# A change to a kernel

A Trainium2 kernel in raw Bass. Each change is traced through the code before it is run; then its result is given, and at the end why.

## The inputs

From the reference program:

~~~python
D_MODEL = 1024
BATCH = 1
SEQ = 1024
DEPTH = 1
N_META = 16
HEAD_DIM = 64
ATTN_HEADS = 8
ATTN_WIDTH = ATTN_HEADS * HEAD_DIM
CONV_WIDTH = D_MODEL - ATTN_WIDTH
CONV_GROUPS = CONV_WIDTH // HEAD_DIM
CONV_K = 3
BLOCK_Q = 128
N_EXPERT_GROUPS = 4
EXPERTS_PER_GROUP = 8
N_EXPERTS = N_EXPERT_GROUPS * EXPERTS_PER_GROUP
TOP_K = 2
D_EXPERT = 512
EXPERT_BLOCK = 128
EPS = 1e-6
MASK_VALUE = -1e30
SPLIT_SIZES = (ATTN_WIDTH, ATTN_WIDTH, ATTN_WIDTH, ATTN_HEADS, CONV_WIDTH, CONV_WIDTH, CONV_WIDTH)
PROJ_COLS = sum(SPLIT_SIZES)
SPLIT_POINTS = tuple(int(p) for p in np.cumsum(SPLIT_SIZES)[:-1])
kernel_name = "hymba_fox_shortconv_hiermoe_block"
_drawn_inputs = setup_inputs
def setup_inputs(seed: int = 0) -> dict:
    key = jax.random.key(seed)
    ks = jax.random.split(key, 20)
    def nrm(k, shape, scale):
        return jax.random.normal(k, shape, jnp.float32) * scale
    return {
        "x": nrm(ks[0], (BATCH, SEQ, D_MODEL), 1.0),
        "meta_tokens": nrm(ks[1], (N_META, D_MODEL), 1.0),
        "norm_mix_g": 1.0 + nrm(ks[2], (DEPTH, D_MODEL), 0.02),
        "w_in": nrm(ks[3], (DEPTH, D_MODEL, PROJ_COLS), D_MODEL ** -0.5),
        "b_forget": jax.random.uniform(ks[4], (DEPTH, ATTN_HEADS), jnp.float32, 1.0, 5.0),
        "q_norm_g": 1.0 + nrm(ks[5], (DEPTH, HEAD_DIM), 0.02),
        "k_norm_g": 1.0 + nrm(ks[6], (DEPTH, HEAD_DIM), 0.02),
        "conv_w": nrm(ks[7], (DEPTH, CONV_K, CONV_WIDTH), CONV_K ** -0.5),
        "attn_out_g": 1.0 + nrm(ks[8], (DEPTH, ATTN_WIDTH), 0.02),
        "conv_out_g": 1.0 + nrm(ks[9], (DEPTH, CONV_WIDTH), 0.02),
        "w_out": nrm(ks[10], (DEPTH, D_MODEL, D_MODEL), D_MODEL ** -0.5),
        "norm_ffn_g": 1.0 + nrm(ks[11], (DEPTH, D_MODEL), 0.02),
        "w_router_group": nrm(ks[12], (DEPTH, D_MODEL, N_EXPERT_GROUPS), D_MODEL ** -0.5),
        "b_router_group": nrm(ks[13], (DEPTH, N_EXPERT_GROUPS), 0.01),
        "w_router_expert": nrm(ks[14], (DEPTH, D_MODEL, N_EXPERTS), D_MODEL ** -0.5),
        "b_router_expert": nrm(ks[15], (DEPTH, N_EXPERTS), 0.01),
        "w_gate": nrm(ks[16], (DEPTH, N_EXPERTS, D_MODEL, D_EXPERT), D_MODEL ** -0.5),
        "w_up": nrm(ks[17], (DEPTH, N_EXPERTS, D_MODEL, D_EXPERT), D_MODEL ** -0.5),
        "w_down": nrm(ks[18], (DEPTH, N_EXPERTS, D_EXPERT, D_MODEL), D_EXPERT ** -0.5),
    }
def setup_inputs(seed=0):
    import zlib
    import numpy as np
    out = dict(_drawn_inputs(seed))
    spreads = {}
    factors = {'q_norm_g': 3.452,
     'k_norm_g': 3.147,
     'attn_out_g': 3.227,
     'conv_out_g': 3.105,
     'norm_ffn_g': 2.898,
     'b_router_group': 6.689,
     'b_router_expert': 5.342}
    for name, (base, spread) in spreads.items():
        noise = np.random.default_rng([zlib.crc32(name.encode()), seed]).standard_normal(out[name].shape)
        drawn = base * np.exp(spread * noise) if base else spread * noise
        out[name] = __import__('jax').numpy.asarray(drawn.astype(out[name].dtype))
    for name, factor in factors.items():
        out[name] = (out[name] * factor).astype(out[name].dtype)
    return out
~~~

## The kernel

This version passes the check below. Parts that the changes do not touch are left out, as marked.

~~~python
import concourse.bass as bass
from concourse import mybir
from contextlib import ExitStack
F32 = mybir.dt.float32
BF16 = mybir.dt.bfloat16
I32 = mybir.dt.int32
U32 = mybir.dt.uint32
F32R = mybir.dt.float32r
ALU = mybir.AluOpType
ACT = mybir.ActivationFunctionType
AX = mybir.AxisListType
P = 128
D = 1024
KT = D // P
T = 1024
NT = T // P
# ... lines 17 to 19 left out
HD = 64
AW = H * HD
# ... lines 22 to 27 left out
NE = 32
# ... lines 29 to 33 left out
MAX_OVER = 2 * T // P - 1
COLS = NE + MAX_OVER + 11
LAST = NE + MAX_OVER + 3
HALF = 64
FIXED = 2
NOWHERE = 1 << 20
WC = 8 + NE
STEPS = T // P
TABC = STEPS * NE
TABW = TABC + 8
DEAL, RUN = 16, P // 16
VC = AW // 2
CT_AT, V_FIRST = 3, 5
HH = H // 2
# ... lines 48 to 50 left out
BASE = 16512
class Plan:
    def __init__(self, nc, at, end):
        self.nc, self.at, self.end = nc, at, end
    def __call__(self, name, shape, dt=F32):
        n = 1
        for s in shape[1:]:
            n *= s
        size = n * (2 if dt == BF16 else 4)
        t = self.nc.alloc_sbuf_tensor_at(name, list(shape), dt, offset=self.at)
        self.at += -(-size // 32) * 32
        assert self.at <= self.end, (name, self.at, self.end)
        return t
# ... lines 64 to 77 left out
R7, R6 = NT - 1, NT - 2
# ... lines 79 to 134 left out
def build(nc, x, meta, g_mix, w_in, b_forget, gq, gk, conv_w, g_attn, g_conv, w_out, g_ffn,
          w_rg, b_rg, w_re, b_re, w_gate, w_up, w_down, out):
    ctx = ExitStack()
    with ctx:
        def sem(name):
            return ctx.enter_context(nc.semaphore(name))
        top = BASE + 212864
        small = Plan(nc, BASE, BASE + 24000)
# ... lines 143 to 178 left out
        gratio = small("gratio", [P, 1])
        gden = small("gden", [P, 1])
        rk2 = small("rk2", [P, 2, NE])
        rank = small("rank", [P, 2])
        over7 = small("over7", [P, 2, 7])
# ... lines 184 to 191 stand in the diff
        bexp = small("bexp", [P, COLS], I32)
        plan = small("plan", [P, 3], I32)
        idxg = small("idxg", [P, 2], I32)
        idxs = small("idxs", [P, 2], I32)
        A0 = small.at
# ... lines 197 to 201 left out
        p.at = x_at + 4 * KT * AW
        conv_at = p.at
        conv = p("conv", [P, CT, T])
        v_at = p.at
# ... lines 206 to 212 left out
        p.at = qT_at + 66560
# ... lines 214 to 262 left out
        zx = Plan(nc, conv_at, v_at)("zx", [P, NT, D // 2])
        Z0, K0, Q0, VB = CT + 1, CT + 3, CT + 5, CT + 6
        head_chunk = {("K", 0): K0, ("K", 1): K0 + 1, ("Q", 0): Q0, ("Q", 1): VB + 1}
        n_chunks = CT + 8
# ... lines 267 to 276 stand in the diff
        u2 = a_("u2", [P, D])
        u2Th = a_("u2Th", [P, KT, P], F32R)
        u2Tl = a_("u2Tl", [P, KT, P], F32R)
        gffn_b = a_("gffn_b", [P, D])
        woh = a_("woh", [P, CT, D], F32R)
        wol = a_("wol", [P, CT, D], F32R)
        probs = a_("probs", [P, 2, 2, KEYS])
        metas = a_("metas", [P, H, META])
        metamin = a_("metamin", [P, H])
        pT_odd = a_("pT_odd", [P, 2 * (NT + 1) * P])
        lgc = a_("lgc", [WC, P])
# ... lines 288 to 295 stand in the diff
        aT = Plan(nc, b_.at, v_at)("aT", [P, CT, P])
# ... lines 297 to 299 left out
        oc = Plan(nc, conv_at, v_at - 4 * 2 * D)
# ... lines 301 to 314 left out
        rowf = oc("rowf", [1, COLS])
        odd = oc("odd", [1, COLS // 2, 2])
        is_small = oc("is_small", [1, COLS])
# ... lines 318 to 320 left out
        w_ = Plan(nc, v_at, top)
        wg = w_("wg", [P, 2, KT, F])
        wu = w_("wu", [P, 2, KT, F])
        wd = w_("wd", [P, 2, FT, D])
        raw = {"g": wg, "u": wu, "d": wd}
# ... lines 326 to 332 stand in the diff
        xh2, xh1 = f_("xh_second", [P, KT, P], F32R), f_("xh_first", [P, KT, P], F32R)
        xl2, xl1 = f_("xl_second", [P, KT, P], F32R), f_("xl_first", [P, KT, P], F32R)
        xh, xl = [xh1, xh2], [xl1, xl2]
        ha = Plan(nc, f_.at, conv_at)("ha", [P, FT, HALF])
# ... lines 337 to 349 stand in the diff
        def buf(job, width, rows=P):
            at = 3 * 512 * side(job)
# ... lines 352 to 363 stand in the diff
        gmix_in = sem("gmix_in")
# ... lines 365 to 382 left out
        pool_step = sem("pool_step")
# ... lines 384 to 424 left out
        rows_out = sem("u2_rows_out")
        h1_out = sem("h1_rows_out")
# ... lines 427 to 429 left out
        slot_ready = sem("slot_ready")
        slots_clear = sem("slot_table_clear")
        slots_out = sem("slots_out")
        table_in = sem("table_in")
        blocks_ready = sem("block_columns_ready")
        codes_ready = sem("expert_codes_ready")
        first_rows_in = sem("first_rows_in")
        routing_operands = sem("routing_operands_ready")
        gate_exp = sem("gate_exp")
# ... lines 439 to 441 left out
        xg_in = [sem("xg_in_0"), sem("xg_in_1")]
# ... lines 443 to 447 left out
        done_with = {m: [sem(f"done_with_{m}_{s}") for s in range(2)] for m in "gud"}
# ... lines 449 to 453 left out
        y_taken = sem("y_taken")
        ys_out = [sem("ys_out_0"), sem("ys_out_1")]
# ... lines 456 to 465 stand in the diff
            eng.wait_ge(used[side(job)], uses(job))
# ... lines 467 to 514 left out
        def _(sp):
            w_in_k = w_in.rearrange("(k p) c -> p k c", p=P)
            def load_x(n):
                t = toks[n]
                src = meta[:, :] if t == NT else x[P * t:P * (t + 1), :]
# ... lines 520 to 550 left out
            for i in range(NT):
# ... lines 552 to 558 left out
                if i == 0:
                    sp.wait_ge(wol_ready, CT)
                else:
                    sp.wait_ge(h1_out, 16 * i)
                    sp.wait_ge(u2_ready, i)
                sp.dma_start(h1b[:, :], dram_part[P * i:P * (i + 1), :]).then_inc(xr_in, 16)
            sp.wait_ge(pv_done, UNITS)
            for e in range(2):
                sp.dma_start(wg[:, e, :, :], w_gate[e].rearrange("(p k) f -> p k f", p=P)).then_inc(wg_in[e], 16)
                sp.dma_start(wu[:, e, :, :], w_up[e].rearrange("(p k) f -> p k f", p=P)).then_inc(wu_in[e], 16)
                if e:
                    wait_x_made(sp, ("L", NT - 1))
                sp.dma_start(wd[:, e, :, :], w_down[e].rearrange("(p k) f -> p k f", p=P)).then_inc(wd_in[e], 16)
            def load_matrix(m, e, b, s):
                src = {"g": w_gate, "u": w_up, "d": w_down}[m]
                sp.wait_ge(done_with[m][s], b // 2 + counted[m][s])
                sp.dma_start(raw[m][:, s, :, :], src[e].rearrange("o (p k) f -> p (o k) f", p=P)
                             ).then_inc(w_in_sems[m][s], 16)
            sp.wait_ge(route_ready, 1)
            sp.wait_ge(blocks_ready, 1)
# ... lines 579 to 592 left out
            load_matrix("g", second, last, 1)
# ... lines 594 to 609 stand in the diff
            def then(ins):
                count[0] += 1
                ins.then_inc(pool_step, 1)
                pool.wait_ge(pool_step, count[0])
            then(nc.gpsimd.memset(eps_b[:], EPS))
            then(nc.gpsimd.memset(ident[:], 0.0))
            nc.gpsimd.affine_select(out=ident[:], in_=ident[:], compare_op=ALU.not_equal, fill=1.0, base=0,
                                    pattern=[[-1, P]], channel_multiplier=1).then_inc(consts, 1)
# ... lines 618 to 621 left out
            then(nc.gpsimd.affine_select(out=maskf[:], in_=maskf[:], compare_op=ALU.is_ge, fill=NEG, base=0,
                                         pattern=[[-1, P]], channel_multiplier=1))
            then(nc.gpsimd.affine_select(out=sel[:].rearrange("h c (r d) -> h c r d", r=2),
                                         in_=sel[:].rearrange("h c (r d) -> h c r d", r=2),
                                         compare_op=ALU.not_equal, fill=1.0, base=0,
                                         pattern=[[-2, CT], [-1, 2], [0, HD]], channel_multiplier=1))
            then(nc.gpsimd.affine_select(out=tri[:], in_=tri[:], compare_op=ALU.is_ge, fill=0.0, base=0,
                                         pattern=[[1, P]], channel_multiplier=-1))
            then(nc.gpsimd.affine_select(out=tris[:], in_=tris[:], compare_op=ALU.is_gt, fill=0.0, base=0,
                                         pattern=[[1, P]], channel_multiplier=-1))
            for n in range(2):
                then(nc.gpsimd.memset(blockones[HD * n:HD * (n + 1), HD * n:HD * (n + 1)], 1.0 / HD))
            then(nc.gpsimd.iota(iota128[:], pattern=[[1, P]], base=0, channel_multiplier=0,
                                allow_small_or_imprecise_dtypes=True))
# ... lines 636 to 646 stand in the diff
            pool.dma_start(gattnT[:, :], g_attn.rearrange("(k p) -> p k", p=P), **slow).then_inc(params, 16)
# ... lines 648 to 654 left out
            pool.dma_start(br_b[:, 0:NG], b_rg.partition_broadcast(P)).then_inc(params, 16)
# ... lines 656 to 662 stand in the diff
                pool.dma_start(zx[:, ts, :], x_tiles[:, ts, cols]).then_inc(zx_in[part][n], 16)
# ... lines 664 to 678 left out
            for n in (1, 0):
# ... lines 680 to 686 left out
                for h in range(H // 2):
# ... lines 688 to 699 stand in the diff
            dealt_rows = dram_slots.rearrange("(c a k) n -> a c (k n)", c=RUN, a=DEAL)
            for i in range(NT):
                if 0 < i < NT - 1:
# ... lines 703 to 721 stand in the diff
            pool.wait_ge(pool_step, count[0])
            nc.gpsimd.iota(expert[:, :], pattern=[[0, 1]], base=0, channel_multiplier=1,
                           allow_small_or_imprecise_dtypes=True).then_inc(codes_ready, 1)
            nc.gpsimd.iota(codes[:, :], pattern=[[NE, STEPS]], base=-TABC, channel_multiplier=1,
                           allow_small_or_imprecise_dtypes=True).then_inc(codes_ready, 1)
            nc.gpsimd.iota(over_no[:, :], pattern=[[1, STEPS - 1]], base=0, channel_multiplier=0,
# ... lines 728 to 761 stand in the diff
                nc.gpsimd.tensor_copy(idxg[:, s:s + 1], column(b, bcol)).then_inc(idx_ready, 1)
                pool.wait_ge(idx_ready, n_idx)
                pool.sem_inc(pool_pass, 1)
# ... lines 765 to 780 stand in the diff
            gather(2, 0, 3)
            gather(3, 1, 4)
# ... lines 783 to 804 stand in the diff
            def start(job):
# ... lines 806 to 918 left out
            def extra(kind, i):
# ... lines 920 to 1140 left out
            pairs_from = pe.value_load(plan[0:1, 0:1], min_val=2, max_val=LAST)
# ... lines 1142 to 1174 left out
        def _(act):
            count = [0]
            A = nc.scalar.activation
            def then(ins):
                count[0] += 1
                ins.then_inc(act_step, 1)
                act.wait_ge(act_step, count[0])
# ... lines 1182 to 1219 left out
            act.wait_ge(consts, 2)
            act.wait_ge(params, 16 * NPAR)
            A(ones64[:, :], blockones[:, :], ACT.Copy).then_inc(exact_ready, 1)
            A(selr[:, :, :], sel[:, :, :], ACT.Copy).then_inc(exact_ready, 1)
            A(wrh[:, :, :], wr[:, :, :], ACT.Copy).then_inc(exact_ready, 1)
            act.wait_ge(consts, 2)
            def conv_root(c):
# ... lines 1227 to 1233 left out
                A(rsb[:, :], rsb[:, :], ACT.Exp, scale=-0.5).then_inc(rsb_ready, 1)
            for c in range(CT):
# ... lines 1236 to 1240 left out
                A(csb[:, :].rearrange("p (j n) -> p j n", j=3), ps[:, b0:b0 + 3, 0:(T + 2) // 3],
                  ACT.Copy).then_inc(used[side(job)], 1)
# ... lines 1243 to 1248 left out
            for n, t in enumerate(toks):
# ... lines 1250 to 1252 left out
                A(v[0:r, t, VC:], ps[0:r, b0, 0:AW - VC], ACT.Copy)
                A(fz[0:r, t, :], ps[0:r, b0, AW - VC:AW - VC + H], ACT.Copy).then_inc(used[side(job)], 1)
                if n == 1:
                    conv_root(CT - 1)
# ... lines 1257 to 1263 stand in the diff
            act.wait_ge(f_ready, 1)
            then(A(fe[:, :, :], fe[:, :, :], ACT.Exp, scale=-1.0))
            A(fe[:, :, :], fe[:, :, :], ACT.Ln, bias=one_b[:, :]).then_inc(fe_ready, 1)
            high_chunk(K0)
            def copy_values(t):
                job, r = ("V", t, 0), rows(t)
                wait_made(act, job)
                A(v[0:r, t, 0:VC], ps[0:r, 3 * side(job), 0:VC], ACT.Copy).then_inc(used[side(job)], 1)
            def copy_heads(n):
# ... lines 1273 to 1277 left out
                own = slice(HH // 2 * part, HH // 2 * (part + 1))
                dst = kT[:, own, slice(*u_cols(t))] if kind == "K" else qT[:, own, P * t:P * (t + 1)]
                A(dst, turned_heads(n).rearrange("p (h n) -> p h n", h=HH // 2)[:, :, 0:r],
                  ACT.Copy).then_inc(heads_out, 1)
            for n, job in enumerate(qk):
# ... lines 1283 to 1291 left out
                if n == CT_AT:
# ... lines 1293 to 1298 left out
                    A(ckT[:, META:].rearrange("p (b n) -> p b n", b=2), ps[0:H, b0:b0 + 2, :], ACT.Copy,
                      scale=-1.0).then_inc(ck_turned, 1)
                    A(ckT[:, 0:META], ps[0:H, b0 + 2, 0:META], ACT.Copy, scale=-1.0).then_inc(ck_turned, 1)
# ... lines 1302 to 1318 left out
            def exponentials(u, a):
                i, c = divmod(u, PAIRS)
                act.wait_ge(scores_taken, 2 * u + a + 1)
                own = probs[:, u % 2, a, 0:width(i)]
                A(own, own, ACT.Exp, bias=negmax[:, u % 2, a:a + 1], scale=-1.0,
                  accum_out=rowsum[:, i % 2, 2 * c + a:2 * c + a + 1]).then_inc(probs_ready, 1)
            def extra(kind, i):
                if kind == "ASQ":
                    act.wait_ge(o_taken, i + 1)
                    if i:
                        wait_x_made(act, ("M", i - 1))
                    then(A(asq[:, :], ot[:, :], ACT.Square))
                    A(asqh[:, :], asq[:, :], ACT.Copy).then_inc(asqh_ready, 1)
                elif kind == "ARS":
                    job = ("M", i)
                    wait_x_made(act, job)
                    if i:
                        act.wait_ge(aT_ready, i)
                    A(rsa[:, :], ps[:, x_bank(job), :], ACT.Ln).then_inc(x_used, 1)
                    wait_x_used(act, job)
                    A(rsa[:, :], rsa[:, :], ACT.Exp, scale=-0.5).then_inc(rsa_ready, 1)
                elif kind == "AH":
                    act.wait_ge(aT_ready, i + 1)
                    if i:
                        wait_x_made(act, ("W1", i - 1))
                    A(aTh[:, :, :], aT[:, :, :], ACT.Copy).then_inc(aTh_ready, 1)
                elif kind == "URS":
                    wait_x_used(act, ("W1", i))
                    then(A(u2sq[:, :], h1b[:, :], ACT.Square, accum_out=ms[:, 2:3]))
                    inv_root(ms[:, 2:3], ms[:, 2:3], 1.0 / D).then_inc(u2rs_ready, 1)
                elif kind == "GE":
                    act.wait_ge(gate_ask, i + 1)
                    A(gex[:, :], lgt[:, 0:NG], ACT.Exp, bias=ngm[:, 0:1], accum_out=gsum[:, :])
                    A(gratio[:, :], top8[:, 1, 1:2], ACT.Exp, bias=ngm[:, 1:2]).then_inc(gate_exp, 1)
                else:
                    job = (kind, i)
                    wait_x_made(act, job)
                    if i:
                        wait_x_made(act, ("L", i - 1))
                    ks = slice(KT // 2 * int(kind[1]), KT // 2 * (int(kind[1]) + 1))
                    A(u2Th[:, ks, :].rearrange("p k n -> p (k n)"), ps[:, x_bank(job), :],
                      ACT.Copy).then_inc(u2Th_ready, 1)
# ... lines 1361 to 1382 left out
            def high(m, b, s, after):
                act.wait_ge(w_in_sems[m][s], 16 * ((b - s) // 2 + 1))
                if after is not None:
                    t, n_done = after
                    act.wait_ge(done_with[m][t], n_done + counted[m][t])
                for n in range(2):
                    A(flat_half(wh[m][:, :, :], n), flat_half(raw_kf(m, s), n), ACT.Copy).then_inc(w_high[m], 1)
# ... lines 1390 to 1396 left out
            nc.scalar.sem_inc(done_with["d"][1], 1)
            nc.scalar.sem_inc(hid_turned, 1)
            nc.scalar.sem_inc(x_taken, 1)
            nc.scalar.sem_inc(h_taken, 1)
            def high_x(b, s):
                act.wait_ge(x_turned, b + 1)
                A(xh[s][:, :, :].rearrange("p k n -> p (k n)"), big[:, 0:D], ACT.Copy).then_inc(xh_ready, 1)
            def take_x(b):
                act.wait_ge(x_turned, b + 1)
                A(xa[:, :, :].rearrange("p k (a c) -> p (k a) c", a=DEAL),
                  big[:, 0:D].rearrange("p (k a c) -> p (k a) c", k=KT, a=DEAL)[:, :, 0:HALF // DEAL],
                  ACT.Copy).then_inc(x_taken, 1)
            def silu(b, s):
                act.wait_ge(done_with["g"][s], b // 2 + 1)
                act.wait_ge(hid_ready, b + 0)
                A(sil[:, :], ps[:, (2, 7)[s], :], ACT.Silu).then_inc(sil_ready, 1)
            def silu_half(b):
                act.wait_ge(done_with["g"][1], b // 2 + 1)
                act.wait_ge(hid_ready, b + 0)
                A(sil[HALF:, :], ps[0:HALF, 7, :], ACT.Silu).then_inc(sil_ready, 1)
            def high_hidden(b):
                act.wait_ge(hid_turned, b + 2)
                A(hh[:, :, :].rearrange("p k n -> p (k n)"), ps[:, 4, :], ACT.Copy).then_inc(hh_ready, 1)
            def take_hidden(b):
# ... lines 1421 to 1435 stand in the diff
            act.wait_ge(route_ready, 1)
# ... lines 1437 to 1447 stand in the diff
                silu(b + 1, 1)
                high("g", b + 2, 0, (1, b // 2 + 1))
                high_x(b + 2, 0)
# ... lines 1451 to 1460 stand in the diff
                high("g", b + 2, 0, (0, b // 2 + 1))
# ... lines 1462 to 1468 stand in the diff
                take_x(b + 3)
# ... lines 1470 to 1482 stand in the diff
            V = nc.vector
            def then(ins):
                count[0] += 1
                ins.then_inc(dve_step, 1)
                dve.wait_ge(dve_step, count[0])
# ... lines 1488 to 1514 left out
            dve.wait_ge(consts, 2)
# ... lines 1516 to 1579 left out
            for n, job in enumerate(qk):
# ... lines 1581 to 1587 left out
                dst = kn[0:r, n % 2, :, :]
# ... lines 1589 to 1591 left out
                src = ps[0:r, 3 * side(job), 0:AW // 2].rearrange("p (h d) -> p h d", h=HH)
# ... lines 1593 to 1602 left out
            def extra(kind, i):
# ... lines 1604 to 1633 left out
                elif kind in ("W0", "W1"):
# ... lines 1635 to 1637 left out
                    own = h1b[:, 512 * int(kind[1]):512 * (int(kind[1]) + 1)]
                    V.tensor_tensor(own, ps[:, x_bank(job), :], own, ALU.add).then_inc(x_used, 1)
# ... lines 1640 to 1646 stand in the diff
                elif kind in ("U0", "U1"):
# ... lines 1648 to 1660 left out
                elif kind == "LT":
# ... lines 1662 to 1665 left out
                    V.tensor_tensor(lgt[:, :], ps[:, x_bank(job), 0:WC], br_b[:, :], ALU.add).then_inc(x_used, 1)
                elif kind == "RT":
# ... lines 1668 to 1679 left out
                    V.tensor_tensor(prev[:, i + 1, :], prev[:, i, :], both[:, i, :], ALU.add).then_inc(both_ready, 1)
# ... lines 1681 to 1708 left out
                elif kind == "HOT":
# ... lines 1710 to 1712 left out
                    then(V.tensor_scalar(rank_hot[:, 0, :], dealt[:, :], rank[:, 0:1], None, ALU.is_equal))
                    V.tensor_scalar(rank_hot[:, 1, :], dealt[:, :], rank[:, 1:2], None,
                                    ALU.is_equal).then_inc(routing_operands, 1)
                elif kind == "FIRST":
# ... lines 1717 to 1724 stand in the diff
                                        ALU.add).then_inc(x_used, 1)
                    else:
                        V.tensor_tensor(idxg[:, :], ps[:, x_bank(job), 0:FIXED], first_sum[:, :],
                                        ALU.add).then_inc(idx_ready, 2)
                        dve.wait_ge(idx_ready, 2)
                        dve.sem_inc(x_used, 1)
                    wait_x_used(dve, job)
                elif kind == "S":
                    then(V.tensor_tensor(over7[:, :, :], bc(rank[:, :], [P, 2, 7]),
# ... lines 1734 to 1746 stand in the diff
                dve.wait_ge(ck_masked[c // 2], H // 2)
# ... lines 1748 to 1824 left out
            extra("FIRST", R7)
            big_one, small_one = kinds[:, 0:1], kinds[:, 1:2]
            then(V.tensor_scalar(valid[:, :], lim[0:NE, :], cnt[:, :], None, ALU.is_lt))
            then(V.tensor_reduce(kinds[:, 2:3], valid[:, :], AX.X, ALU.add))
# ... lines 1829 to 1834 stand in the diff
            wait_x_made(dve, job)
# ... lines 1836 to 1845 left out
            then(V.tensor_scalar(halves[:, :], halves[:, :], -2, None, ALU.bitwise_and))
            then(V.tensor_copy(from_pairs, halves[:, :]))
            then(V.tensor_scalar(from_pairs, from_pairs, float(FIXED), None, ALU.add))
            then(V.tensor_copy(plan[0:1, 0:1], from_pairs[0:1, :]))
# ... lines 1850 to 1856 stand in the diff
            then(V.scalar_tensor_tensor(m0, small_one, sums[:, 1:2], m0, ALU.mult, ALU.add))
            then(V.tensor_scalar(place_m[:, 1:], over_no[:, :], over_at, None, ALU.add))
            then(V.scalar_tensor_tensor(spare, in_pairs, float(-FIXED), from_pairs, ALU.add, ALU.add))
# ... lines 1860 to 1876 left out
            wait_x_made(dve, job)
# ... lines 1878 to 1887 stand in the diff
                dve.wait_ge(w_high[m], 2 * nth + n + 1)
# ... lines 1889 to 1892 left out
            def hidden(b, s):
                dve.wait_ge(sil_ready, b + 1)
                dve.wait_ge(done_with["u"][s], b // 2 + 1)
                dve.wait_ge(hid_turned, b + 1)
                V.tensor_tensor(hid[:, :], sil[:, :], ps[:, 3, :], ALU.mult).then_inc(hid_ready, 1)
            def hidden_half(b):
                dve.wait_ge(sil_ready, b + 1)
                dve.wait_ge(done_with["u"][1], b // 2 + 1)
                dve.wait_ge(hid_turned, b + 1)
                V.tensor_tensor(hid[HALF:, :], sil[HALF:, :], ps[HALF:, 7, :], ALU.mult).then_inc(hid_ready, 1)
# ... lines 1903 to 1908 left out
            pairs_from = dve.value_load(plan[0:1, 0:1], min_val=2, max_val=LAST)
# ... lines 1910 to 1929 left out
            with dve.Fori(pairs_from, last, 2) as b:
# ... lines 1931 to 1936 left out
                hidden(b + 2, 0)
# ... lines 1938 to 1949 stand in the diff
def kernel(**inputs):
# ... lines 1951 to 1966 left out
~~~

## The check

Each version is built for the chip and then run in the instruction-level simulator with its race detector on. The run must end, and the outputs must be finite and agree with the reference within bounds. A version can fail by a data race, a semaphore race, a deadlock, NaN or inf, wrong values, a read of memory that it has not written, or a refusal by the build. The simulator fills memory that was never written with NaN and refuses most reads of bytes that still belong to an earlier tile. The race detector takes semaphore waits and drains, with what follows from them, as order. Queue order serves between TensorE's matmuls and transposes, except in the row-tile case below; on another engine it does not order a compute instruction's write after an earlier compute instruction's read, whatever the distance. It also counts as data races, when nothing orders them, two engines on one PSUM bank and 32-partition quadrant, reads included; two matmuls from different row tiles of one tiling mode into one bank and quadrant; and two Pool instructions in which different Q7 cores both read or both write the same 16 partitions, the cores being counted from each operand's start partition. A wait on an engine's compute instruction covers its earlier compute instructions. Most reads of SBUF or PSUM bytes last written under another tensor's name are refused, padding included.

## Change 1, to the kernel above

~~~diff
--- before.py
+++ after.py
@@ -184,8 +184,7 @@
         lim = small("lim", [P, 7])
         jblk = small("jblk", [P, 2])
         sloti = small("sloti", [P, 2, NT], I32)
-        aux = small("aux", [P, 2, NT], I32)
-        gates = small("gates", [P, 2, NT])
+        aux = small("aux", [P, 2, NT, 2], I32)
         eps_b = small("eps_b", [P, 1])
         one_b = small("one_b", [P, 1])
         bcol = small("bcol", [P, COLS], I32)
@@ -267,10 +266,7 @@
         chunk_raw = [(raw_a, raw_b)[u % 2] for u in range(CT + 1)] + [raw_z] * 2 + [raw_c] * 5
         chunk_parts = ([conv_parts[u % 2] for u in range(CT + 1)] + [z_parts[1], z_parts[0]] +
                        k_parts + [q_parts, v_parts, q_parts])
-        tab = Plan(nc, conv_at - 8 * TABW, conv_at)("tab", [P, 2 * TABW], I32)
-        lists_at = conv_at - 8 * TABW - 4 * 64
-        o_ = Plan(nc, lists_at, conv_at)
-        scol = o_("scol", [1, COLS], I32)
+        blank = Plan(nc, conv_at - 4 * TABC, conv_at)("blank", [P, TABC], I32)
         a_ = Plan(nc, A0, conv_at)
         wo = Plan(nc, A0, conv_at)("wo", [P, CT, D])
         h1b = a_("h1b", [P, D])
@@ -288,8 +284,7 @@
         row_codes = a_("row_codes", [P, NT])
         first_code = a_("first_code", [P, 2, FIXED])
         first_sum = a_("first_sum", [P, FIXED])
-        first_rows = a_("first_rows", [P, FIXED], I32)
-        assert a_.at <= lists_at
+        first_rows = a_("first_rows", [P, FIXED, 2], I32)
         ckT = Plan(nc, conv_at, v_at)("ckT", [H, KEYS])
         b_ = Plan(nc, conv_at, v_at)
         pT = [b_("pT_even", [P, 2 * (NT + 1) * P]), pT_odd]
@@ -326,7 +321,7 @@
         wlow_ = Plan(nc, v_at, top)
         wl = {"g": wlow_("wg_low", [P, 2, KT, F], F32R), "u": wlow_("wu_low", [P, 2, KT, F], F32R),
               "d": wlow_("wd_low", [P, 2, KT, F], F32R)}
-        f_ = Plan(nc, A0, lists_at)
+        f_ = Plan(nc, A0, conv_at)
         sil = f_("sil", [P, F])
         hid = f_("hid", [P, F])
         xa = Plan(nc, f_.at, conv_at)("xa", [P, KT, HALF])
@@ -337,13 +332,13 @@
         hh = f_("hh", [P, FT, P], F32R)
         hl = f_("hl", [P, FT, P], F32R)
         wh = {m: f_(f"w{m}_high", [P, KT, F], F32R) for m in "dug"}
+        tab = Plan(nc, f_.at, conv_at)("tab", [P, 4 * TABW], I32)
+        tab_gate = f_("tab_gate", [P, 4 * TABW])
+        scol = f_("scol", [1, COLS], I32)
+        gate_col = f_("gate_col", [1, COLS + 1], I32)
         e_ = Plan(nc, v_at - 4 * (2 * 2 * D), v_at)
         yb = e_("yb", [P, 2, D])
         xg = e_("xg", [P, 2, D])
-        l_ = Plan(nc, v_at, top)
-        h1t = l_("h1t", [P, NT, D])
-        y0 = l_("y0", [P, NT, D])
-        y1 = l_("y1", [P, NT, D])
         ps = ctx.enter_context(nc.psum_tensor("ps", [P, 8, 512], F32))
         OB = 6
         big = ps[:, :, :].rearrange("p b n -> p (b n)")
@@ -352,12 +347,10 @@
             return big[0:rows, at:at + width]
         def turned_heads(n):
             return ps[:, 6 + n % 2, 0:2 * P]
-        dram_u2 = nc.dram_tensor("u2_rows", [2 * T, D], F32).ap()
+        dram_u2 = nc.dram_tensor("u2_rows", [T, D], F32).ap()
         dram_part = nc.dram_tensor("conv_part_rows", [T, D], F32).ap()
         dram_ck = nc.dram_tensor("minus_cum_gates", [H * KEYS], F32).ap()
-        dram_h1 = nc.dram_tensor("h1_rows", [T, D], F32).ap()
-        ys = nc.dram_tensor("expert_rows", [2 * T, D], F32).ap()
-        dram_slots = nc.dram_tensor("slot_table", [P * TABC, 1], I32).ap()
+        dram_slots = nc.dram_tensor("slot_table", [P * TABC, 2], I32).ap()
         made = [sem("ring_made_0"), sem("ring_made_1")]
         used = [sem("ring_used_0"), sem("ring_used_1")]
         consts = sem("consts")
@@ -456,10 +449,6 @@
         idx_ready = sem("idx_ready")
         pool_pass = sem("pool_pass")
         yb_free = sem("yb_free")
-        all_out = sem("all_expert_rows_out")
-        y_in = [sem(f"y_in_{t}") for t in range(NT)]
-        fin_ready = sem("fin_ready")
-        fin_out = sem("fin_out")
         def wait_made(eng, job):
             eng.wait_ge(made[side(job)], uses(job))
         def wait_used(eng, job):
@@ -594,16 +583,6 @@
             load_matrix("u", second, last, 1)
             load_matrix("d", first, last, 0)
             load_matrix("d", second, last, 1)
-            for s in range(2):
-                sp.wait_ge(done_with["g"][s], last // 2 + 1)
-            sp.wait_ge(h1_out, 16 * NT)
-            for t in range(NT):
-                sp.dma_start(h1t[:, t, :], dram_h1[P * t:P * (t + 1), :]).then_inc(y_in[t], 16)
-            sp.wait_ge(all_out, 1)
-            for t in range(NT):
-                for dst, src in ((y0, ys[P * t:P * (t + 1), :]),
-                                 (y1, ys[T + P * t:T + P * (t + 1), :])):
-                    sp.dma_start(dst[:, t, :], src).then_inc(y_in[t], 16)
         @block.gpsimd
         def _(pool):
             count = [0]
@@ -636,11 +615,11 @@
             then(nc.gpsimd.iota(iotag[:], pattern=[[1, NG], [0, EG]], base=0, channel_multiplier=0,
                                 allow_small_or_imprecise_dtypes=True))
             for k in range(2):
-                then(nc.gpsimd.iota(aux[:, k, :], pattern=[[P, NT]], base=T * k, channel_multiplier=1))
+                then(nc.gpsimd.iota(aux[:, k, :, 0], pattern=[[P, NT]], base=0, channel_multiplier=1))
             then(nc.gpsimd.iota(lim[:], pattern=[[P, 7]], base=P, channel_multiplier=0,
                                 allow_small_or_imprecise_dtypes=True))
             then(nc.gpsimd.memset(prev[:, 0, :], 0.0))
-            nc.gpsimd.memset(tab[:], NOWHERE).then_inc(consts, 1)
+            nc.gpsimd.memset(blank[:], NOWHERE).then_inc(consts, 1)
             slow = dict(allow_slow_non_contiguous=True)
             pool.dma_start(wr[:, :, 0:NG], w_rg.rearrange("(k p) c -> p k c", p=P), **slow).then_inc(params, 16)
             pool.dma_start(wr[:, :, WC - NE:], w_re.rearrange("(k p) c -> p k c", p=P), **slow).then_inc(params, 16)
@@ -656,7 +635,8 @@
             pool.dma_start(br_b[:, WC - NE:], b_re.partition_broadcast(P)).then_inc(params, 16)
             pool.wait_ge(consts, 2)
             slot_rows = dram_slots.rearrange("(p c) n -> p (c n)", p=P)
-            pool.dma_start(slot_rows, tab[:, 0:TABC]).then_inc(slots_clear, 16)
+            for n in range(2):
+                pool.dma_start(slot_rows[:, TABC * n:TABC * (n + 1)], blank[:, :]).then_inc(slots_clear, 16)
             x_tiles = x.rearrange("(t p) c -> p t c", p=P)
             def load_zx(part, n):
                 ts, cols = slice(NT // 2 * n, NT // 2 * (n + 1)), slice(D // 2 * part, D // 2 * (part + 1))
@@ -688,12 +668,12 @@
                     own = half_ck[:, h, META:].rearrange("p (t k) -> p t k", k=P)
                     nc.gpsimd.tensor_tensor(own, own, maskf[:, :].unsqueeze(1).broadcast_to([P, NT, P]),
                                             ALU.add).then_inc(ck_masked[n], 1)
-            pool.wait_ge(slots_clear, 16)
+            pool.wait_ge(slots_clear, 32)
             def place(i):
                 pool.wait_ge(slot_ready, i + 1)
                 for k in range(2):
                     nc.gpsimd.indirect_dma_start(
-                        out=dram_slots[:, :], in_=aux[:, k, i:i + 1], in_offset=None,
+                        out=dram_slots[:, :], in_=aux[:, k, i, :], in_offset=None,
                         out_offset=bass.IndirectOffsetOnAxis(ap=sloti[:, k, i:i + 1].bitcast(U32), axis=0),
                         bounds_check=last_slot, oob_is_err=False).then_inc(slots_out, 16)
             last_slot = pool.to_reg(P * TABC - 1)
@@ -703,19 +683,18 @@
                     place(i - 1)
                 elif i:
                     pool.wait_ge(slots_out, 16 * 2 * (NT - 2))
-                    pool.dma_start(first_rows[:, :], dealt_rows[:, :, 0:FIXED],
+                    pool.dma_start(first_rows[:, :, :].rearrange("p k n -> p (k n)"), dealt_rows[:, :, 0:2 * FIXED],
                                    allow_slow_non_contiguous=True).then_inc(first_rows_in, 16)
                     pool.wait_ge(pv_done, UNITS)
                     nc.gpsimd.iota(dealt[:, :].rearrange("p (a c) -> p a c", a=DEAL), pattern=[[1, DEAL], [DEAL, RUN]], base=0,
                                    channel_multiplier=0, allow_small_or_imprecise_dtypes=True).then_inc(codes_ready, 1)
                 wait_x_used(pool, ("W1", i))
-                pool.dma_start(dram_h1[P * i:P * (i + 1), :], h1b[:, :]).then_inc(h1_out, 16)
+                pool.dma_start(out[P * i:P * (i + 1), :], h1b[:, :]).then_inc(h1_out, 16)
                 if i == 1:
                     nc.gpsimd.iota(row_codes[:, :], pattern=[[P, NT]], base=-NOWHERE, channel_multiplier=1,
                                    allow_small_or_imprecise_dtypes=True).then_inc(codes_ready, 1)
                 pool.wait_ge(u2_ready, i + 1)
-                for k in range(2 if i < NT - 1 else 1):
-                    pool.dma_start(dram_u2[T * k + P * i:T * k + P * (i + 1), :], u2[:, :]).then_inc(rows_out, 16)
+                pool.dma_start(dram_u2[P * i:P * (i + 1), :], u2[:, :]).then_inc(rows_out, 16)
             place(R6)
             nc.gpsimd.memset(xg[:], 0.0).then_inc(pool_step, 1)
             count[0] += 1
@@ -728,34 +707,34 @@
                            allow_small_or_imprecise_dtypes=True).then_inc(codes_ready, 1)
             nc.gpsimd.iota(odd[:, :, :], pattern=[[0, COLS // 2], [1, 2]], base=0, channel_multiplier=0,
                            allow_small_or_imprecise_dtypes=True).then_inc(codes_ready, 1)
-            last_row = pool.to_reg(2 * T - 1)
             last_token = pool.to_reg(T - 1)
-            pool.wait_ge(rows_out, 32 * NT - 16)
+            pool.wait_ge(rows_out, 16 * NT)
             for s in range(2):
                 pool.wait_ge(idx_ready, s + 1)
                 nc.gpsimd.indirect_dma_start(
-                    out=xg[:, s, :], out_offset=None, in_=dram_u2[0:T, :],
+                    out=xg[:, s, :], out_offset=None, in_=dram_u2[:, :],
                     in_offset=bass.IndirectOffsetOnAxis(ap=idxg[:, s:s + 1].bitcast(U32), axis=0),
                     bounds_check=last_token, oob_is_err=False).then_inc(xg_in[s], 16)
                 pool.sem_inc(yb_free, 1)
             pool.sem_inc(yb_free, 1)
             place(NT - 1)
-            pool.dma_start(dram_u2[2 * T - P:, :], u2[:, :]).then_inc(rows_out, 16)
             pool.wait_ge(slots_out, 16 * 2 * NT)
-            nc.gpsimd.memset(tab[:, TABC:], NOWHERE).then_inc(pool_step, 1)
+            nc.gpsimd.memset(tab[:, 2 * TABC:], NOWHERE).then_inc(pool_step, 1)
             count[0] += 1
             pool.wait_ge(pool_step, count[0])
-            pool.dma_start(tab[:, 0:TABC], dealt_rows).then_inc(table_in, 16)
-            pool.dma_start(tab[0:HALF, TABW:TABW + TABC], dealt_rows[:, 0:HALF // DEAL, :]).then_inc(table_in, 16)
-            pool.wait_ge(table_in, 32)
-            pool.wait_ge(rows_out, 32 * NT)
+            pool.dma_start(tab[:, 0:2 * TABC], dealt_rows).then_inc(table_in, 16)
+            for n in range(2):
+                pool.dma_start(tab[HALF * n:HALF * (n + 1), 2 * TABW:2 * (TABW + TABC)],
+                               dealt_rows[:, 0:HALF // DEAL, :]).then_inc(table_in, 16)
+            pool.wait_ge(table_in, 48)
+            pool.wait_ge(h1_out, 16 * NT)
             pool.wait_ge(route_ready, 1)
             pool.wait_ge(blocks_ready, 1)
             last = pool.value_load(plan[0:1, 2:3], min_val=4, max_val=LAST)
             def column(b, columns):
                 if isinstance(b, int) and b < FIXED:
-                    return tab[:, b:b + 1]
-                c = pool.value_load(columns[0:1, bass.ds(b, 1)], min_val=0, max_val=TABW + TABC)
+                    return tab[:, 2 * b:2 * b + 1]
+                c = pool.value_load(columns[0:1, bass.ds(b, 1)], min_val=0, max_val=2 * (TABW + TABC))
                 return tab[:, bass.ds(c, 1)]
             def gather(b, s, n_idx):
                 pool.wait_ge(x_turned, b - 1)
@@ -765,16 +744,16 @@
                 nc.gpsimd.indirect_dma_start(
                     out=xg[:, s, :], out_offset=None, in_=dram_u2[:, :],
                     in_offset=bass.IndirectOffsetOnAxis(ap=idxg[:, s:s + 1].bitcast(U32), axis=0),
-                    bounds_check=last_row, oob_is_err=False).then_inc(xg_in[s], 16)
+                    bounds_check=last_token, oob_is_err=False).then_inc(xg_in[s], 16)
             def scatter(b, s, n_idx):
                 nc.gpsimd.tensor_copy(idxs[:, s:s + 1], column(b, scol)).then_inc(idx_ready, 1)
                 pool.wait_ge(idx_ready, n_idx)
                 pool.wait_ge(y_taken, b + 2)
                 pool.sem_inc(pool_pass, 1)
                 nc.gpsimd.indirect_dma_start(
-                    out=ys[:, :], in_=yb[:, s, :], in_offset=None,
+                    out=out[:, :], in_=yb[:, s, :], in_offset=None,
                     out_offset=bass.IndirectOffsetOnAxis(ap=idxs[:, s:s + 1].bitcast(U32), axis=0),
-                    bounds_check=last_row, oob_is_err=False).then_inc(ys_out[s], 16)
+                    bounds_check=last_token, oob_is_err=False, compute_op=ALU.add).then_inc(ys_out[s], 16)
             def free_result(s, n):
                 pool.wait_ge(ys_out[s], 16 * n)
                 pool.sem_inc(yb_free, 1)
@@ -783,22 +762,22 @@
             gather(4, 0, 5)
             scatter(0, 0, 6)
             gather(5, 1, 7)
+            free_result(0, 1)
             scatter(1, 1, 8)
-            free_result(0, 1)
             with pool.Fori(2, last, 2) as i:
                 for s in range(2):
                     gather(i + s + 4, s, 2 * (i + s) + 5)
+                    free_result(1 - s, i // 2 + s)
                     scatter(i + s, s, 2 * (i + s) + 6)
-                    free_result(1 - s, i // 2 + s)
             for s in range(2):
-                scatter(last + s, s, 2 * last + 5 + s)
                 if s == 0:
                     free_result(1, last // 2)
+                else:
+                    pool.wait_ge(ys_out[0], 16 * (last // 2 + 1))
+                scatter(last + s, s, 2 * last + 5 + s)
             for s in range(2):
                 pool.wait_ge(ys_out[s], 16 * (last // 2 + 1))
                 pool.wait_ge(xg_in[s], 16 * (last // 2 + 2))
-            pool.wait_ge(h1_out, 16 * NT)
-            pool.sem_inc(all_out, 1)
         @block.tensor
         def _(pe):
             mm = nc.tensor.matmul
@@ -1257,7 +1236,7 @@
                 if n == 3:
                     act.wait_ge(chunk_low, 2 * (CT + 1))
                     act.wait_ge(conv_done, CT)
-                    act.wait_ge(slots_clear, 16)
+                    act.wait_ge(slots_clear, 32)
                     for c in range(CT):
                         A(conv_h[:, c, :], conv[:, c, :], ACT.Copy).then_inc(conv_h_ready, 1)
             high_chunk(Z0 + 1)
@@ -1421,15 +1400,19 @@
                 act.wait_ge(hid_turned, b + 2)
                 A(ha[:, :, :], ps[:, 4, :].rearrange("p (k n) -> p k n", k=FT)[:, :, HALF:],
                   ACT.Copy).then_inc(h_taken, 1)
-            def take_y(n_done, n_free, s):
+            def gate(b, half):
+                c = act.value_load(gate_col[0:1, bass.ds(b + 1, 1)], min_val=0, max_val=2 * (TABW + TABC))
+                return tab_gate[slice(HALF * half, HALF * (half + 1)) if half is not None else slice(0, P), 1:][
+                    :, bass.ds(c, 1)]
+            def take_y(b, n_done, n_free, s):
                 act.wait_ge(done_with["d"][s], n_done + counted["d"][s])
                 act.wait_ge(yb_free, n_free)
-                A(yb[:, s, :], big[:, 5 * 512:7 * 512], ACT.Copy).then_inc(y_taken, 1)
+                A(yb[:, s, :], big[:, 5 * 512:7 * 512], ACT.Copy, scale=gate(b, None)).then_inc(y_taken, 1)
             def take_y_half(b):
                 act.wait_ge(done_with["d"][1], b // 2 + 1 + counted["d"][1])
                 act.wait_ge(yb_free, b + 2)
-                then(A(yb[0:HALF, 1, 0:512], ps[0:HALF, 5, :], ACT.Copy))
-                A(yb[0:HALF, 1, 512:], ps[HALF:, 6, :], ACT.Copy).then_inc(y_taken, 1)
+                then(A(yb[0:HALF, 1, 0:512], ps[0:HALF, 5, :], ACT.Copy, scale=gate(b, 0)))
+                A(yb[0:HALF, 1, 512:], ps[HALF:, 6, :], ACT.Copy, scale=gate(b, 1)).then_inc(y_taken, 1)
             high_x(0, 0)
             act.wait_ge(done_with["g"][0], 1)
             A(sil[:, :], ps[:, 2, :], ACT.Silu).then_inc(sil_ready, 1)
@@ -1437,11 +1420,13 @@
             pairs_from = act.value_load(plan[0:1, 0:1], min_val=2, max_val=LAST)
             last = act.value_load(plan[0:1, 2:3], min_val=4, max_val=LAST)
             wait_x_used(act, ("PLACE", 0))
-            act.wait_ge(rows_out, 32 * NT)
+            act.wait_ge(rows_out, 16 * NT)
+            act.wait_ge(table_in, 48)
+            act.wait_ge(blocks_ready, 1)
             with act.Fori(0, pairs_from, 2) as b:
                 high("g", b + 1, 1, (0, b // 2 + 1))
                 high_x(b + 1, 1)
-                take_y(b // 2, b + 1, 1)
+                take_y(b - 1, b // 2, b + 1, 1)
                 high("d", b, 0, (1, b // 2))
                 high("u", b + 1, 1, (0, b // 2 + 1))
                 high_hidden(b)
@@ -1451,10 +1436,10 @@
                 high("u", b + 2, 0, (1, b // 2 + 1))
                 high("d", b + 1, 1, (0, b // 2 + 1))
                 high_hidden(b + 1)
-                take_y(b // 2 + 1, b + 2, 0)
+                take_y(b, b // 2 + 1, b + 2, 0)
                 silu(b + 2, 0)
             take_x(pairs_from + 1)
-            take_y(pairs_from // 2, pairs_from + 1, 1)
+            take_y(pairs_from - 1, pairs_from // 2, pairs_from + 1, 1)
             high("d", pairs_from, 0, (1, pairs_from // 2))
             with act.Fori(pairs_from, last, 2) as b:
                 high_hidden(b)
@@ -1462,7 +1447,7 @@
                 silu_half(b + 1)
                 high_x(b + 2, 0)
                 high("u", b + 2, 0, (0, b // 2 + 1))
-                take_y(b // 2 + 1, b + 2, 0)
+                take_y(b, b // 2 + 1, b + 2, 0)
                 take_hidden(b + 1)
                 silu(b + 2, 0)
                 take_y_half(b + 1)
@@ -1470,13 +1455,9 @@
                 high("d", b + 2, 0, (0, b // 2 + 1))
             high_hidden(last)
             silu_half(last + 1)
-            take_y(last // 2 + 1, last + 2, 0)
+            take_y(last, last // 2 + 1, last + 2, 0)
             take_hidden(last + 1)
             take_y_half(last + 1)
-            for t in range(NT):
-                act.wait_ge(fin_ready, t + 1)
-                act.dma_start(out[P * t:P * (t + 1), :], h1t[:, t, :]).then_inc(fin_out, 16)
-            act.wait_ge(fin_out, 16 * NT)
         @block.vector
         def _(dve):
             count = [0]
@@ -1640,7 +1621,7 @@
                 elif kind == "U2":
                     dve.wait_ge(u2rs_ready, i + 1)
                     if i:
-                        dve.wait_ge(rows_out, 32 * i)
+                        dve.wait_ge(rows_out, 16 * i)
                         wait_x_made(dve, ("U1", i - 1))
                     V.scalar_tensor_tensor(u2[:, :], h1b[:, :], ms[:, 2:3], gffn_b[:, :], ALU.mult,
                                            ALU.mult).then_inc(u2_ready, 1)
@@ -1717,8 +1698,7 @@
                     job = ("FIRST", i)
                     if i == R6:
                         dve.wait_ge(first_rows_in, 16)
-                        then(V.tensor_scalar(first_rows[:, :], first_rows[:, :], NOWHERE + T - 1, None, ALU.bitwise_and))
-                        then(V.tensor_copy(first_sum[:, :], first_rows[:, :]))
+                        then(V.tensor_copy(first_sum[:, :], first_rows[:, :, 0]))
                     wait_x_made(dve, job)
                     if i == R6:
                         V.tensor_tensor(first_sum[:, :], ps[:, x_bank(job), 0:FIXED], first_sum[:, :],
@@ -1734,13 +1714,14 @@
                                          lim[:, :].unsqueeze(1).broadcast_to([P, 2, 7]), ALU.is_ge))
                     then(V.tensor_reduce(jblk[:, :], over7[:, :, :], AX.X, ALU.add))
                     then(V.scalar_tensor_tensor(rank[:, :], rank[:, :], float(TABC), expid[:, :, i], ALU.mult, ALU.add))
-                    V.scalar_tensor_tensor(sloti[:, :, i], jblk[:, :], float(NE - P * TABC), rank[:, :],
-                                           ALU.mult, ALU.add).then_inc(slot_ready, 1)
+                    then(V.scalar_tensor_tensor(sloti[:, :, i], jblk[:, :], float(NE - P * TABC), rank[:, :],
+                                                ALU.mult, ALU.add))
                 else:
                     dve.wait_ge(gate_exp, i + 1)
                     then(V.scalar_tensor_tensor(gden[:, :], gratio[:, :], 1.0, gsum[:, :], ALU.add, ALU.mult))
-                    then(V.reciprocal(gates[:, 0, i:i + 1], gden[:, :]))
-                    V.tensor_tensor(gates[:, 1, i:i + 1], gates[:, 0, i:i + 1], gratio[:, :], ALU.mult)
+                    first_gate, second_gate = (aux[:, k, i, 1:2].bitcast(F32) for k in range(2))
+                    then(V.reciprocal(first_gate, gden[:, :]))
+                    V.tensor_tensor(second_gate, first_gate, gratio[:, :], ALU.mult).then_inc(slot_ready, 1)
             def take_scores(u, a):
                 i, c = divmod(u, PAIRS)
                 dve.wait_ge(scores_made, 2 * u + a + 1)
@@ -1829,6 +1810,7 @@
             then(V.tensor_scalar(big_one, cnt[:, :], float(HALF), free_expert[:, :], ALU.is_gt, ALU.mult))
             V.tensor_tensor(small_one, free_expert[:, :], big_one, ALU.subtract).then_inc(routing_operands, 1)
             extra("S", R7)
+            extra("GT", R7)
             then(V.tensor_scalar(fixed_at[:, :], expert[:, :], float(FIXED), None, ALU.is_lt))
             then(V.tensor_tensor(fixed_at[:, :], fixed_at[:, :], expert[:, :], ALU.mult))
             job = ("KIND", 0)
@@ -1850,7 +1832,6 @@
             then(V.tensor_scalar(plan[0:1, 1:2], from_pairs[0:1, :], 0.5, None, ALU.mult))
             then(V.scalar_tensor_tensor(spare, in_pairs, 2.0, from_pairs, ALU.mult, ALU.add))
             V.tensor_scalar(plan[0:1, 2:3], spare[0:1, :], -2.0, None, ALU.add).then_inc(route_ready, 1)
-            extra("GT", R7)
             dve.wait_ge(h1_out, 16 * NT)
             m0 = place_m[:, 0:1]
             then(V.tensor_tensor(m0, big_one, sums[:, 0:1], ALU.mult))
@@ -1878,10 +1859,14 @@
             V.tensor_scalar(rowf[:, :], ps[0:1, x_bank(job), 0:COLS], float(TABC), None, ALU.add).then_inc(x_used, 1)
             wait_x_used(dve, job)
             then(V.tensor_copy(bcol[0:1, :], rowf[:, :]))
+            then(V.tensor_scalar(bexp[0:1, :], bcol[0:1, :], NE - 1, None, ALU.bitwise_and))
+            then(V.tensor_scalar(rowf[:, :], rowf[:, :], 2.0, None, ALU.mult))
+            then(V.tensor_copy(bcol[0:1, :], rowf[:, :]))
             then(V.scalar_tensor_tensor(is_small[:, :], iota128[0:1, 0:COLS], from_pairs[0:1, :],
                                         odd[:, :, :].rearrange("p n t -> p (n t)"), ALU.is_ge, ALU.mult))
-            then(V.scalar_tensor_tensor(scol[:, :], is_small[:, :], float(TABW), rowf[:, :], ALU.mult, ALU.add))
-            V.tensor_scalar(bexp[0:1, :], bcol[0:1, :], NE - 1, None, ALU.bitwise_and).then_inc(blocks_ready, 1)
+            then(V.scalar_tensor_tensor(scol[:, :], is_small[:, :], float(2 * TABW), rowf[:, :], ALU.mult, ALU.add))
+            V.memset(gate_col[0:1, 0:1], 0)
+            V.tensor_copy(gate_col[0:1, 1:], scol[0:1, :]).then_inc(blocks_ready, 1)
             dve.wait_ge(w_high["u"], 2)
             rest("u", 0, 1)
             def low_half(m, nth, s, n):
@@ -1938,12 +1923,6 @@
                 low("d", nth + 1, 0)
             low_hidden(last, last // 2 + half_from)
             hidden_half(last + 1)
-            for t in range(NT):
-                dve.wait_ge(y_in[t], 48)
-                then(V.scalar_tensor_tensor(h1t[:, t, :], y0[:, t, :], gates[:, 0, t:t + 1], h1t[:, t, :],
-                                            ALU.mult, ALU.add))
-                V.scalar_tensor_tensor(h1t[:, t, :], y1[:, t, :], gates[:, 1, t:t + 1], h1t[:, t, :],
-                                       ALU.mult, ALU.add).then_inc(fin_ready, 1)
 _ORDER = ["x", "meta_tokens", "norm_mix_g", "w_in", "b_forget", "q_norm_g", "k_norm_g", "conv_w", "attn_out_g",
           "conv_out_g", "w_out", "norm_ffn_g", "w_router_group", "b_router_group", "w_router_expert",
           "b_router_expert", "w_gate", "w_up", "w_down"]
~~~

### Trace

1. The diff, in order.
 - `aux` becomes `[P, 2, NT, 2]` and `gates` goes.
 - `tab` and `scol` leave the end of the A0 region, and `blank` (I32) takes `conv_at - 4 * TABC`.
 - `first_rows` gets a pair axis.
 - After `wh` come `tab` (I32, `4 * TABW` columns), `tab_gate` (F32, same shape), `scol` and `gate_col`; `h1t`, `y0`, `y1` go.
 - `dram_u2` shrinks to `[T, D]`, `dram_slots` gets two words a row, `dram_h1` and `ys` go.
 - Semaphores `all_out`, `y_in`, `fin_ready`, `fin_out` go, with the SP loads and the final ACT and DVE loops.
 - Pool: token iota, two clears, pair placement, h1 to `out`, one u2 store, three table loads, accumulating scatter into `out`, earlier `free_result`.
 - ACT: `slots_clear` 32, `gate()` and `scale=` in `take_y` and `take_y_half`, `rows_out` 128, `table_in` 48.
 - DVE: gates into `aux`, `slot_ready` moved to GT, `extra("GT", R7)` earlier, `bcol` doubled, `scol`, `gate_col`.

2. Constants. T=1024, so NT=8, STEPS=8, TABC=8*32=256, TABW=264. MAX_OVER=15, COLS=32+15+11=58. `tab` is 1056 words, 4224 bytes a partition. `dram_slots` holds 128*256 rows of 2 words; viewed with 128 partitions it is 512 words, so the two clears of 256 words from `blank` fill it. Their count is 2*16=32, which both Pool and ACT now await. `blank` is read by DMA only, and was written by the memset awaited through `consts`. That closes.

3. Placement. `aux[:, k, i, 0]` is the token P*i+p from the iota; column 1 is written by DVE through a bitcast of `aux` itself, the same tensor name. `slot_ready` now fires on the `second_gate` instruction. Could it fire before `sloti` is written? For R7, `extra("S", R7)` stands before `extra("GT", R7)`, and S ends in `then`, so `sloti` is complete. For earlier i the order of the extras lies in left-out lines. The count remains one per i, and `place(i)` waits for i+1.

4. u2 and h1. One store per tile gives 16*8=128 on `rows_out`, matching `16 * NT` in Pool and ACT and `16 * i` at U2. `dram_u2` now has T rows and gathers are bounded by T-1, so NOWHERE rows are skipped. h1 goes to `out`; the Pool wait `h1_out, 16 * NT` comes before any scatter. Ordered.

5. Scatter order. Accumulating DMAs on shared rows need the earlier semaphore, says the Trainium skill's DMA page. `scatter(0, 0, 6)` is followed by `free_result(0, 1)`, a wait for ys_out[0]>=16, then `scatter(1, 1, 8)`. Loop i=2, s=0: `free_result(1, 1)` waits for scatter 1; s=1: `free_result(0, 2)` waits for scatter 2. At the end `free_result(1, last // 2)` comes before scatter(last), and ys_out[0] at 16*(last/2+1) before the last one. Scatters never overlap each other. Does the earlier wait starve ACT? yb_free starts at 3, take_y(0) needs 2 and take_y(1) needs 3; scatter 1 needs y_taken 3, already possible. No cycle there.

6. Column arithmetic. `rowf` is copied to `bcol`, `bexp` is taken with 31, then rowf doubles and `bcol` is rewritten, each step under `then`. `scol` adds 2*264=528 for small blocks. `gate_col[0]` is 0 and `gate_col[1:]` is `scol`. ACT's `gate(b)` loads `gate_col[b + 1]`: for b=-1 it reads entry 0, c=0, word 1. For a maximal c of 1040, the slice `1:` makes word 1041, below 1056. In bounds. A `[P, 1]` fp32 scale operand is legal for ACTIVATE. `blocks_ready` comes from the last DVE copy, and ACT awaits it.

7. Who writes what `gate` reads? The return is `tab_gate[..., 1:][:, bass.ds(c, 1)]`. `tab = Plan(nc, f_.at, conv_at)("tab", ...)` takes address f_.at from a separate Plan, which does not advance `f_`. The next line, `tab_gate = f_("tab_gate", ...)`, starts at that same f_.at. So the two names share all 4224 bytes. The writes are `memset(tab[:, 2 * TABC:], NOWHERE)`, the DMA into `tab[:, 0:2 * TABC]` and two into `tab[HALF * n:..., 2 * TABW:...]`: all under `tab`. No printed line writes `tab_gate`.

8. Could a left-out line write it? The name is new in this diff, and every added line is printed, so nothing outside can refer to it. The ACT waits `table_in` 48 and `blocks_ready` order the read after the loads, so time order is sound; the name is not. The check refuses most reads of bytes last written under another tensor's name. Other overlays with printed accesses, `xa` for one, fill their own name before use (`take_x` writes `xa`), and `aux` is reinterpreted with `bitcast` on one tensor. Here reinterpretation goes through a second allocation, and the read is refused.

9. When does it come? In ACT's loop at b=0, `take_y(b - 1, b // 2, b + 1, 1)` calls `gate(-1, None)` with c=0, reading word 1 of every partition, last written by the DMA into `tab[:, 0:512]`. It happens on every schedule, before any scatter.

10. The half blocks. Formerly only partitions 0-63 of the small columns held rows; the rest were NOWHERE. Now `for n in range(2)` gives partitions 64-127 the same tokens. `scatter` copies `column(b, scol)` for all 128 partitions, so every token of a small block is named twice, the second from `yb[HALF:, 1, :]`, which `take_y_half` never writes. Those rows hold an earlier full block's result. The Trainium skill's DMA page says a repeated index in one accumulating scatter keeps just one addend, and here one of the two is stale. On a chip wrong values would follow, but only once the small-block loop or its tail scatters, well after step 9.

11. Relocation of `tab`, `scol`, `gate_col`. The memset of `tab` comes after slots_out 256, hence after DVE's R7 gate. Which attention buffers lay at f_.at depends on left-out sizes; no conflict can be shown.

12. Weighing. Step 9 is certain and earliest: ACT's first copy scaled by a gate reads `tab_gate`, whose bytes were last written as `tab`. Step 10 is a second fault, giving wrong values later on a chip. The forecast is a refused read, with step 10's fault next should aliased names be tolerated.

Verdict before the run: it reads memory that it has not written, or goes out of bounds (chance of passing: 4 in 100).

### Result

The version read memory that it had not written, or went out of bounds.

~~~text
RuntimeError: Attempt to read data for sbuf tensor tab_gate_219 (id: 176) accessed memory that's potentially conflicting with
  - tab_218 (line 60, 
~~~

## Trying a fix

Steps 7 to 9 found it: `tab_gate_219` is ACT's gate read, `tab_218` the name that wrote those bytes; the message is cut there. The gate needs a bitcast of `tab`. Step 10's repeated tokens in the half columns also need NOWHERE on partitions 64-127, so both are mended.

~~~diff
--- before.py
+++ after.py
@@ -333,6 +333,5 @@
         hl = f_("hl", [P, FT, P], F32R)
         wh = {m: f_(f"w{m}_high", [P, KT, F], F32R) for m in "dug"}
-        tab = Plan(nc, f_.at, conv_at)("tab", [P, 4 * TABW], I32)
-        tab_gate = f_("tab_gate", [P, 4 * TABW])
+        tab = f_("tab", [P, 4 * TABW], I32)
         scol = f_("scol", [1, COLS], I32)
         gate_col = f_("gate_col", [1, COLS + 1], I32)
@@ -450,4 +449,5 @@
         pool_pass = sem("pool_pass")
         yb_free = sem("yb_free")
+        half_rows_cut = sem("half_rows_cut")
         def wait_made(eng, job):
             eng.wait_ge(made[side(job)], uses(job))
@@ -728,4 +728,7 @@
                                dealt_rows[:, 0:HALF // DEAL, :]).then_inc(table_in, 16)
             pool.wait_ge(table_in, 48)
+            nc.gpsimd.memset(tab[HALF:, 2 * TABW:2 * (TABW + TABC)].rearrange("p (k n) -> p k n", n=2)[:, :, 0],
+                             NOWHERE).then_inc(half_rows_cut, 1)
+            pool.wait_ge(half_rows_cut, 1)
             pool.wait_ge(h1_out, 16 * NT)
             pool.wait_ge(route_ready, 1)
@@ -1403,6 +1406,6 @@
             def gate(b, half):
                 c = act.value_load(gate_col[0:1, bass.ds(b + 1, 1)], min_val=0, max_val=2 * (TABW + TABC))
-                return tab_gate[slice(HALF * half, HALF * (half + 1)) if half is not None else slice(0, P), 1:][
-                    :, bass.ds(c, 1)]
+                part = slice(HALF * half, HALF * (half + 1)) if half is not None else slice(0, P)
+                return tab[part, 1:].bitcast(F32)[:, bass.ds(c, 1)]
             def take_y(b, n_done, n_free, s):
                 act.wait_ge(done_with["d"][s], n_done + counted["d"][s])
@@ -1423,4 +1426,5 @@
             act.wait_ge(rows_out, 16 * NT)
             act.wait_ge(table_in, 48)
+            act.wait_ge(half_rows_cut, 1)
             act.wait_ge(blocks_ready, 1)
             with act.Fori(0, pairs_from, 2) as b:
~~~

The gate is now read under the name that wrote it, and `tab` takes from `f_` the 4224 bytes that `tab_gate` took, so `scol` stays put. The Pool memset restores NOWHERE in the even words of partitions 64-127 and keeps the gate words; `half_rows_cut` orders it before Pool and ACT reads. The risks are the slice after a bitcast and the order of earlier S and GT extras, likely sound but left out. A pass is more likely than not. Chance of passing: 76 in 100.

The patched version passed the check.

The pass confirms that the gate may be read through a bitcast of `tab`. The memset also removes step 10's repeated rows, but no run tested the two hunks apart, and the patched version was not run on a chip. The patch cures both and gives up nothing of the change. ACT's wait on `table_in` is now implied by `half_rows_cut`, so it adds no order.

## Why change 1 failed

The check refuses most reads of bytes last written under another tensor's name. Before the change the gates lay in their own tensor `gates`, so no table word was read as F32. By the code a chip would read the same bytes, so only the checker objects to this read.

The repeated rows are a fault of their own. By the Trainium skill's DMA page, a row index repeated in one accumulating scatter keeps one addend. Before the change the half columns held NOWHERE on partitions 64-127, and the bounds check skipped those rows.

The trace in hindsight. Step 7 decided it, by seeing that the separate `Plan` leaves `f_.at` unmoved; step 8 applied the naming rule and step 9 found the likely first reader. The failing run stopped before step 10's second fault could show; the patched version lacks it. Steps 3 and 11 left doubts on left-out lines, the order of the earlier extras and the old buffers under `tab`; the pass shows that neither fails the check.

To carry over. When a change reads a buffer through another allocation over the same bytes, in the same dtype or another, check under which name the bytes were last written: this checker refuses most reads of bytes last written under another name even when address and order are right, while a bitcast of the one tensor is accepted.
